# A change to a kernel

A Trainium2 kernel in raw Bass. Each change is traced through the code before it is run; then its result is given, and at the end why.

## The inputs

From the reference program:

~~~python
D_MODEL = 1024
BATCH = 1
SEQ = 1024
DEPTH = 2
GRID_W = 64
CTX_LEN = 256
HEAD_DIM = 64
ROPE_THETA = 10000.0
NORM_EPS = 1e-6
Q_BLOCK = 128
A_HEADS = 4
A_KV_HEADS = 2
B_HEADS = 4
B_QK_DIM = 32
B_V_DIM = 2 * B_QK_DIM
C_HEADS = 8
C_HEAD = 64
C_WIDTH = C_HEADS * C_HEAD
C_DECAY_LORA = 64
C_ICL_LORA = 64
C_GATE_LORA = 128
N_DIR = 2
C_GN_EPS = 64e-5
A_Q = A_HEADS * HEAD_DIM
A_KV = A_KV_HEADS * HEAD_DIM
B_Q = B_HEADS * 2 * B_QK_DIM
B_V = B_HEADS * B_V_DIM
C_SLICE = 3 * C_WIDTH + N_DIR * C_DECAY_LORA + N_DIR * C_ICL_LORA + C_GATE_LORA
IN_SPLITS = (A_Q, A_Q + A_KV, A_Q + 2 * A_KV, A_Q + 2 * A_KV + B_Q, A_Q + 2 * A_KV + 2 * B_Q, A_Q + 2 * A_KV + 2 * B_Q + B_V)
IN_WIDTH = A_Q + 2 * A_KV + 2 * B_Q + B_V + C_SLICE
MIX_WIDTH = A_HEADS * HEAD_DIM + B_HEADS * B_V_DIM + C_WIDTH
N_GROUPS = 4
EXPERTS_PER_GROUP = 8
N_EXPERTS = N_GROUPS * EXPERTS_PER_GROUP
TOP_K = 2
EXPERT_FF = 512
EXPERT_BLOCK = 128
~~~

The reference program's inputs, by name, type and shape:

~~~text
x: float32 [1, 1024, 1024]
c: float32 [1, 1024]
ctx: float32 [1, 256, 1024]
c_ctx: float32 [1024]
w_mod: float32 [2, 1024, 6144]
b_mod: float32 [2, 6144]
g_mix: float32 [2, 1024]
g_ffn: float32 [2, 1024]
w_in: float32 [2, 1024, 3200]
a_q_gain: float32 [2, 64]
a_k_gain: float32 [2, 64]
b_lq1: float32 [2, 32]
b_lk1: float32 [2, 32]
b_lq2: float32 [2, 32]
b_lk2: float32 [2, 32]
b_subln: float32 [2, 64]
c_mu: float32 [2, 1920]
c_w0: float32 [2, 2, 512]
c_w2: float32 [2, 2, 64, 512]
c_a0: float32 [2, 2, 512]
c_a2: float32 [2, 2, 64, 512]
c_g2: float32 [2, 128, 512]
c_k_k: float32 [2, 512]
c_k_a: float32 [2, 512]
c_r_k: float32 [2, 8, 64]
c_ln_w: float32 [2, 512]
c_ln_b: float32 [2, 512]
w_out: float32 [2, 1024, 1024]
r_w_group: float32 [2, 1024, 4]
r_b_group: float32 [2, 4]
r_w_expert: float32 [2, 1024, 32]
r_b_expert: float32 [2, 32]
e_w1: float32 [2, 32, 1024, 512]
e_w3: float32 [2, 32, 1024, 512]
e_w2: float32 [2, 32, 512, 1024]
g_final: float32 [1024]
~~~

## The kernel

This version passes the check below. Parts that the changes do not touch are left out, as marked.

~~~python
from contextlib import ExitStack, contextmanager
import numpy as np
import concourse.bass as bass
from concourse import mybir
F32 = mybir.dt.float32
I32 = mybir.dt.int32
U32 = mybir.dt.uint32
ALU = mybir.AluOpType
ACT = mybir.ActivationFunctionType
AX = mybir.AxisListType
ds = bass.ds
P = 128
D = 1024
DT = D // P
DEPTH = 2
# ... lines 16 to 18 left out
NT = TOK // P
CT = CTX // P
# ... lines 21 to 23 left out
HD = 64
A_Q, A_KV, B_Q, B_V = 256, 128, 256, 256
ATT = A_Q + 2 * A_KV + 2 * B_Q + B_V
CW = 512
CH = 8
# ... lines 29 to 32 left out
NG, EPG, NE, FF = 4, 8, 32, 512
# ... lines 34 to 41 left out
BLOCKS = [sum(-(-sum(int(c, 16) for c in g) // 4) for g in o) for o in ORDER]
# ... lines 43 to 48 left out
TRIO = 3
OVER = -(-max(most_over(layer) for layer in range(DEPTH)) // TRIO) * TRIO
NB = max(BLOCKS) + OVER
C = 64
# ... lines 53 to 64 left out
def phase(nc):
    sems = []
    with ExitStack() as ctx:
        def sb(name, shape, dt=F32):
            return ctx.enter_context(nc.sbuf_tensor(nc_name(name), shape, dt))
        def sem(name):
            s = nc.alloc_semaphore(nc_name(name))
            sems.append(s)
            return s
# ... lines 74 to 77 left out
def nc_name(name):
    _names[name] = _names.get(name, 0) + 1
    return f"{name}_{_names[name]}"
def rows(ap, start, n=P):
    return ap[ds(start, n), :]
def rope_tables():
    def table(dim):
# ... lines 85 to 94 left out
    cb, sb = table(32)
    return np.concatenate([np.tile(ca, 6), np.tile(cb, 16), np.tile(sa, 6), np.tile(sb, 16)], -1)
ROPE_W = 6 * 64 + 16 * 32
def scan_constants():
    i = np.arange(C)
    before = [i[:, None] < i[None, :], i[:, None] > i[None, :]]
# ... lines 101 to 111 left out
    while n < C:
        up = (i[:, None] // (2 * n) == i[None, :] // (2 * n)) & (i[:, None] // n != i[None, :] // n)
        levels.append(np.concatenate([(up & before[1 - z]).astype(np.float32) for z in range(NZ)], 0))
        n *= 2
# ... lines 116 to 125 stand in the diff
        self.qkT = nc.dram_tensor("s_qkT", [A_Q + A_KV + 2 * B_Q, TOK], F32).ap()
        self.v = nc.dram_tensor("s_v", [TOK, A_KV + B_V], F32).ap()
        self.y = nc.dram_tensor("s_y", [TOK, D], F32).ap()
# ... lines 129 to 133 left out
def modulation_phase(nc, net, ps):
# ... lines 135 to 139 left out
    ins = net.ins
    with phase(nc) as (sb, sem):
# ... lines 142 to 149 left out
        w_used, added, stored = (sem(n) for n in ("w_used", "added", "stored"))
        chunk = lambda t, layer, c: t[32 * (c % QC):32 * (c % QC) + 2, layer, c // QC, :]
        def store(eng, layer, first):
# ... lines 153 to 159 stand in the diff
                sp.dma_start(cond[:, 1, :], ins["c_ctx"].rearrange("(p t) -> p t", t=DT)).then_inc(cond_in, 16)
                for n in range(DEPTH * DT):
                    layer, t = n // DT, n % DT
                    if n >= WB:
                        sp.wait_ge(w_used, n - WB + 1)
                    src = ins["w_mod"][layer].rearrange("(p t) n -> p t n", t=DT)[:, t, :]
                    sp.dma_start(wt[n % WB][:], src).then_inc(w_in[n % WB], 16)
                for layer in range(DEPTH):
                    store(sp, layer, 0)
            @block.scalar
            def _(act_e):
                act_e.wait_ge(cond_in, 32)
                act_e.activation(sig[:], cond[:], ACT.Sigmoid).then_inc(sig_done, 1)
                for layer in range(DEPTH):
                    for c in range(NCH):
                        src = ins["b_mod"][layer][c * NW:(c + 1) * NW].partition_broadcast(2)
                        act_e.dma_start(chunk(bias, layer, c), src).then_inc(b_in, 16)
                for layer in range(DEPTH):
                    store(act_e, layer, 1)
                act_e.wait_ge(stored, DEPTH * NCH * 16)
            @block.vector
            def _(dve):
                dve.wait_ge(sig_done, 1)
                dve.tensor_tensor(act[:].rearrange("p t j -> p j t"), cond[:], sig[:], ALU.mult).then_inc(act_done, 1)
                dve.wait_ge(b_in, DEPTH * NCH * 16)
                for layer in range(DEPTH):
                    dve.wait_ge(w_used, (layer + 1) * DT)
                    for c in range(NCH):
                        q = slice(32 * (c % QC), 32 * (c % QC) + 2)
                        dve.tensor_tensor(chunk(res, layer, c), ps[q, layer * NBK + c // QC, :], chunk(bias, layer, c),
                                          ALU.add).then_inc(added, 1)
            @block.tensor
            def _(pe):
                pe.wait_ge(act_done, 1)
                for n in range(DEPTH * DT):
                    layer, t = n // DT, n % DT
                    pe.wait_ge(w_in[n % WB], (n // WB + 1) * 16)
                    for c in range(NCH):
                        q = slice(32 * (c % QC), 32 * (c % QC) + 2)
                        mm = pe.matmul(ps[q, layer * NBK + c // QC, :], act[:, t, :], wt[n % WB][:, c * NW:(c + 1) * NW],
                                       start=(t == 0), stop=(t == DT - 1))
                    mm.then_inc(w_used, 1)
# ... lines 202 to 212 left out
def input_projection_phase(nc, net, ps, layer):
    ins = net.ins
    LAST = 2 * NT
    SHIFTED = ((0, 112), (112, P - 1))
    with phase(nc) as (sb, sem):
        ident = sb("ident", [P, P])
# ... lines 219 to 235 left out
        small, st, qst = sb("small", [P, 4]), sb("st", [P, 4, CH]), sb("qst", [P, 2, 3, 6])
# ... lines 237 to 242 left out
        square = sq[:, 0:A_Q + A_KV]
        ident_in, c_in, half_set = (sem(n) for n in ("ident_in", "c_in", "half_set"))
# ... lines 245 to 247 left out
        x_in, x_used, sq_done, mean_done, root_done, h_done = (
            sem(n) for n in ("x_in", "x_used", "sq_done", "mean_done", "root_done", "h_done"))
# ... lines 250 to 276 left out
        with nc.Block() as block:
            @block.sync
            def _(sp):
                def load_x(t):
# ... lines 281 to 283 left out
                    sp.dma_start(x[:], stream_rows(net, layer, seg, n)).then_inc(x_in, 16)
                def load_mod(j):
                    m = net.mod[layer][j]
                    sp.dma_start(G[:, j, :], m[D:2 * D].partition_broadcast(P)).then_inc(g_in[j], 16)
# ... lines 288 to 301 left out
                def load_prev(j):
# ... lines 303 to 307 left out
                    before = ins["k_zero"] if j in (0, CT) else po[(j - 1) % 3][P - 1:P, :]
# ... lines 309 to 337 left out
                def load_rope(a):
# ... lines 339 to 342 left out
                    table = ins["k_rope"].rearrange("t (j w) -> t j w", j=2)
# ... lines 344 to 350 left out
                def store_qk(a):
                    sp.wait_ge(qk_done, 2 * (a + 1))
                    dst = net.qkT.rearrange("(b p) t -> p b t", p=P)[:, :, a * P:(a + 1) * P]
# ... lines 354 to 394 left out
            def _(pool):
# ... lines 396 to 456 left out
            def _(act):
# ... lines 458 to 520 left out
            def _(dve):
# ... lines 522 to 564 left out
                def directions(j):
# ... lines 566 to 575 left out
                    for z in range(NZ):
                        dve.tensor_tensor(k_out[:, z, :], k_out[:, z, :], K(j), ALU.add)
                        last = dve.scalar_tensor_tensor(b_out[:, z, :], a_out[:], -1.0, pre[:, 2 + z, :],
# ... lines 579 to 600 left out
                def rope_a(a):
# ... lines 602 to 606 left out
                    last = dve.tensor_tensor(heads, heads, qst[:, a % 2, 2, :].unsqueeze(2).broadcast_to([P, 6, HD]),
                                             ALU.mult)
                    if a >= CT:
# ... lines 610 to 619 left out
                        last = dve.tensor_tensor(qk[:, A], qk[:, A], turned[:, A], ALU.add)
# ... lines 621 to 645 left out
            def _(pe):
                pe.wait_ge(ident_in, 16)
                def project(i, c):
                    if not 0 <= i < LAST or c >= len(chunks(i)):
                        return
                    _, n = chunks(i)[c]
# ... lines 652 to 732 left out
HEADS = 8
GROUPS = 4
# ... lines 735 to 738 left out
def attention_phase(nc, net, ps, layer):
    ins = net.ins
# ... lines 741 to 744 left out
    with phase(nc) as (sb, sem):
        ident = sb("ident", [P, P])
# ... lines 747 to 763 left out
        yo = sb("yo", [P, HEADS * HD])
# ... lines 765 to 768 left out
        c_in, v_in, lam_ready, lam_exp, half_set = (
            sem(n) for n in ("c_in", "v_in", "lam_ready", "lam_exp", "half_set"))
        k_in, q_in = [sem(f"k_in{g}") for g in range(GROUPS)], [sem(f"q_in{b}") for b in range(2)]
        pool_step = sem("pool_step")
        scores, max_done, exp_done, comb_done = (
# ... lines 774 to 786 left out
        class Part:
# ... lines 788 to 802 left out
            def bank(self, par, first, g, place):
                w = 2 * self.nc + 1
                if g < 0:
                    before = -w
                elif first:
                    before = g * w - (w - self.nc) * (g > 0)
                else:
                    before = g * w + (g > 1)
# ... lines 811 to 825 left out
        with nc.Block() as block:
            @block.sync
            def _(sp):
# ... lines 829 to 860 left out
            def _(pool):
                for j, src in enumerate(("b_lq1", "b_lq2", "b_lk1", "b_lk2")):
                    pool.dma_start(lam_in[:, j, :], ins[src][layer].partition_broadcast(P)).then_inc(c_in, 16)
                gain = ins["b_subln"][layer].partition_broadcast(P).unsqueeze(1).broadcast_to([P, 4, HD])
                pool.dma_start(sub_gain[:], gain).then_inc(c_in, 16)
                pool.memset(minus_half[:], -0.5).then_inc(half_set, 1)
                pool.wait_ge(half_set, 1)
                pool.wait_ge(k_in[0], 16 * 8)
                pool.dma_start(V[:], net.v.rearrange("(t p) n -> p t n", p=P)).then_inc(v_in, 16)
                for pt in PARTS:
                    def y_rms(i):
                        pool.wait_ge(y_mean, pt.tiles(i) + 1)
                        pool.sem_inc(pool_step, 1)
                        pool.tensor_tensor(yst[:, 2, :], yst[:, 1, :], minus_half[:, 0:4], ALU.pow).then_inc(y_root, 1)
                    def tile(i, par, first, last, nth):
                        if not first:
                            y_rms(i - 1)
                        if last:
                            y_rms(i)
                    tiles(pool, pt.n, tile)
# ... lines 881 to 1103 left out
def scan_phase(nc, net, ps, layer):
    ins = net.ins
    PAIR = 2
    TOP = LEVELS - 1
    PAIRS = (NC_CTX + NC_LAT) // PAIR
    net.ahead = ExitStack()
    net.w_out = net.ahead.enter_context(nc.sbuf_tensor(nc_name("w_out"), [P, DT, D], F32))
    net.w_route = net.ahead.enter_context(nc.sbuf_tensor(nc_name("w_route"), [P, DT, NG + NE], F32))
    with phase(nc) as (sb, sem):
        ahead_in = sem("ahead_in")
        ident = sb("ident", [P, P])
# ... lines 1115 to 1118 left out
        ones = sb("ones", [P, 1])
# ... lines 1120 to 1128 left out
        Ym, T, TT = (sb(n, [P, PAIR, CH, C]) for n in ("Ym", "T", "TT"))
        inv = [sb(f"inv{b}", [P, PAIR, CH, C]) for b in range(2)]
        X = sb("X", [P, CH, C])
        state = sb("state", [P, 2, CH, C])
        yo = sb("yo", [P, PAIR, CW])
# ... lines 1134 to 1139 left out
        c_in, ones_set, cums, ends, exps, end_exp, scaled = (
            sem(n) for n in ("c_in", "ones_set", "cums", "ends", "exps", "end_exp", "scaled"))
# ... lines 1142 to 1155 left out
        def steps(eng, step):
# ... lines 1157 to 1162 left out
        with nc.Block() as block:
            @block.sync
            def _(sp):
# ... lines 1166 to 1226 left out
            def _(pool):
                pool.memset(ones[:], 1.0).then_inc(ones_set, 1)
                pool.memset(state[:, 0], 0.0).then_inc(ones_set, 1)
                if layer == 0:
                    pool.memset(zero[:], 0.0).then_inc(zero_set, 1)
                    pool.wait_ge(zero_set, 1)
                    pieces = 0
                    for b in range(min(BLOCKS), NB):
                        if (b - min(BLOCKS)) % 3 == 0:
                            pool.wait_ge(top_done, min(PAIRS, (b - min(BLOCKS)) // 3 + 1) * PAIR)
                        for c in range(D // CW):
                            pool.dma_start(net.ye[b * P:(b + 1) * P, c * CW:(c + 1) * CW], zero[:]
                                           ).then_inc(ye_clear, 16)
                            pieces += 1
                    pool.wait_ge(ye_clear, 16 * pieces)
            @block.scalar
            def _(act):
                act.wait_ge(c_in, 96)
                def step(i, ahead, behind, par, nth):
                    k = i + 1
                    c0 = (i - 1) * PAIR
                    def exp(j, kind):
                        act.wait_ge(cums, i * 4 + (2 * j + kind + 1))
                        dst = kbt[par] if kind else rat
                        act.activation(by_half(dst, j), ps[:, 2 * kind:2 * kind + 2, :].rearrange(
                            "p z (h d) -> p z h d", d=HD), ACT.Exp).then_inc(exps, 1)
                    def end():
# ... lines 1254 to 1301 left out
            def _(dve):
# ... lines 1303 to 1382 left out
            def _(pe):
                pe.wait_ge(c_in, 96)
                pe.wait_ge(ones_set, 2)
                def step(i, ahead, behind, par, nth):
# ... lines 1387 to 1401 left out
                    def end():
# ... lines 1403 to 1554 left out
def mix_output_phase(nc, net, ps, layer):
    ins = net.ins
# ... lines 1557 to 1560 left out
    with phase(nc) as (sb, sem):
        ident = sb("ident", [P, P])
# ... lines 1563 to 1570 left out
        ysq, xg, fs = sb("ysq", [P, CW]), sb("xg", [P, D]), sb("fs", [P, D])
        yT, fT = sb("yT", [P, DT, P]), sb("fT", [P, DT, P])
        st, small = sb("st", [P, 5, CH]), sb("small", [P, 4])
        ident_in, ln_in, mod_in = sem("ident_in"), sem("ln_in"), sem("mod_in")
        yd_in, gb_in, ya_in, x_in = ([sem(f"{s}{b}") for b in range(2)] for s in ("yd_in", "gb_in", "ya_in", "x_in"))
# ... lines 1576 to 1586 left out
        with nc.Block() as block:
            @block.sync
            def _(sp):
# ... lines 1590 to 1617 left out
            def _(pool):
                bc = lambda ap: ap.partition_broadcast(P)
                pool.dma_start(lnw[:], bc(ins["c_ln_w"][layer])).then_inc(ln_in, 16)
                pool.dma_start(lnb[:], bc(ins["c_ln_b"][layer])).then_inc(ln_in, 16)
                for j in reversed(range(conds)):
                    pool.dma_start(GA[:, j, :], bc(net.mod[layer][j][2 * D:3 * D])).then_inc(mod_in, 16)
                pool.dma_start(gain[:], bc(ins["g_ffn"][layer])).then_inc(mod_in, 16)
                for j in reversed(range(conds)):
                    pool.dma_start(G[:, j, :], bc(net.mod[layer][j][4 * D:5 * D])).then_inc(mod_in, 16)
                    pool.dma_start(S[:, j, :], bc(net.mod[layer][j][3 * D:4 * D])).then_inc(mod_in, 16)
            @block.scalar
            def _(act):
# ... lines 1630 to 1669 left out
            def _(dve):
# ... lines 1671 to 1711 left out
                def norm_y(t):
# ... lines 1713 to 1731 left out
                    dve.sem_inc(y_read, 1)
                    dve.sem_inc(y_done, 1)
                def keep_logits(t):
                    dve.wait_ge(lg_ps, t + 1)
                    dve.tensor_copy(net.logits[:, T0 + t, :], ps[:, FB, 0:RW]).then_inc(lg_used, 1)
# ... lines 1737 to 1759 left out
            def _(pe):
# ... lines 1761 to 1802 left out
def expert_plan(layer):
    left = list(enumerate(ROOM[layer]))
    blocks, ranks, first_unit = [], [], {}
# ... lines 1806 to 1817 left out
    return blocks, ranks, [first_unit[r] for r in range(NE)]
def strips(block):
    out = []
    for p, lo, hi, _, _ in block:
# ... lines 1822 to 1826 left out
def expert_phase(nc, net, ps, layer):
    ins = net.ins
    HF = FF // P
    t0 = CT if layer == DEPTH - 1 else 0
    n = NT - t0
    blocks = expert_plan(layer)[0]
    K = len(blocks)
    NX = 3
    ROUND = 1.5 * 2.0 ** 23
# ... lines 1836 to 1847 stand in the diff
        ex = sb("ex", [P, 2, NT, NG + 1])
# ... lines 1849 to 1861 stand in the diff
        w3 = [sb(f"w3{b}", [P, DT, FF]) for b in range(3)]
        w2 = [sb(f"w2{b}", [P, HF, D]) for b in range(3)]
        xg = [sb(f"xg{b}", [P, D]) for b in range(NX)]
        xT = sb("xT", [P, DT, P])
# ... lines 1866 to 1879 stand in the diff
        w1_in = [sem(f"w1_in{b}") for b in range(3)]
        w3_in = [sem(f"w3_in{b}") for b in range(3)]
        w2_in = [sem(f"w2_in{b}") for b in range(3)]
        w1_free, w3_free, w2_free = sem("w1_free"), sem("w3_free"), sem("w2_free")
        x_in = [sem(f"x_in{b}") for b in range(NX)]
# ... lines 1885 to 1889 left out
        XB, UP, DN, TH = 0, 2, 4, 6
        def done_in(k):
            return sum(final for *_, final in blocks[k])
        def overflow(eng, block):
            used = eng.value_load(net.blocks[0:1, OVER:OVER + 1], min_val=0, max_val=OVER)
            with eng.Fori(0, OVER // TRIO) as g:
                with eng.If(g * TRIO < used):
                    for j in range(TRIO):
                        block(g * TRIO + j)
# ... lines 1899 to 1917 stand in the diff
                sp.sem_inc(ov_free, 1)
                sp.wait_ge(ids_done, 1)
                def load(w, name, e, done):
# ... lines 1921 to 1925 left out
                def load_in(e, s):
                    v = expert_at(e)
                    sp.wait_ge(w1_free, e + 1)
                    load(w1[s], "e_w1", v, w1_in[s])
                    sp.wait_ge(w3_free, e + 1)
                    load(w3[s], "e_w3", v, w3_in[s])
                def load_out(e, s):
                    v = expert_at(e)
# ... lines 1934 to 1940 stand in the diff
                load_in(NE - 1, (NE - 1) % 3)
                load_out(NE - 2, (NE - 2) % 3)
                load_out(NE - 1, (NE - 1) % 3)
# ... lines 1944 to 1954 left out
            def _(pool):
                pool.memset(ones[:], 1.0).then_inc(ones_set, 1)
                pool.wait_ge(table_done, 1)
                for k in range(K):
                    b = k % NX
                    if k >= NX:
                        pool.wait_ge(x_ps, k - NX + 1)
                    pool.sem_inc(pool_step, 1)
                    pool.indirect_dma_start(xg[b][:], None, net.f,
                                            bass.IndirectOffsetOnAxis(idx[:, k:k + 1], 0)
                                            ).then_inc(x_in[b], 16)
                def extra(i):
                    pool.wait_ge(x_ps, i + K)
                    pool.wait_ge(ov_idx, i + 1)
                    pool.sem_inc(pool_step, 1)
                    pool.indirect_dma_start(xg[0][:], None, net.f, bass.IndirectOffsetOnAxis(ov_row[:, 0:1], 0)
                                            ).then_inc(ov_x, 16)
                overflow(pool, extra)
            @block.scalar
            def _(act):
                act.wait_ge(diff_done, 1)
                act.activation(ex[:, 1, T], ex[:, 0, T], ACT.Exp).then_inc(exp_done, 1)
# ... lines 1977 to 1980 left out
                def sigmoid(k, experts):
                    act.wait_ge(up, k + 1)
                    if experts:
                        act.sem_inc(w3_free, experts)
# ... lines 1985 to 1987 left out
                def store(k, row0, b, free, experts, done):
                    act.wait_ge(down, k + 1)
                    if experts:
                        act.sem_inc(free, experts)
                    act.activation(yo[b][:], ps[:, DN:DN + 2, :], ACT.Copy).then_inc(y_done, 1)
                    act.wait_ge(y_done, k + 1)
                    act.dma_start(rows(net.ye, row0), yo[b][:]).then_inc(done, 16)
# ... lines 1995 to 2005 left out
                def extra(i):
# ... lines 2007 to 2010 left out
                    act.sem_inc(act_step, 1)
                overflow(act, extra)
            @block.vector
            def _(dve):
                wideE = lambda v: v.unsqueeze(1).broadcast_to([P, n, NE])
                gl, el = lg[:, T, 0:NG], lg[:, T, NG:]
                one, two = chosen[:, T, 0, :], chosen[:, T, 1, :]
                def along(v, width):
                    return v.unsqueeze(2).broadcast_to([P, n, width])
                def first_largest(v, order, best, work, out, width):
                    dve.tensor_reduce(top[:, best, T], v, AX.X, ALU.max)
                    dve.drain()
                    dve.tensor_tensor(work, v, along(top[:, best, T], width), ALU.is_equal)
                    dve.drain()
                    dve.tensor_tensor(work, work, order.unsqueeze(1).broadcast_to([P, n, width]), ALU.mult)
                    dve.drain()
                    dve.tensor_reduce(top[:, best + 1, T], work, AX.X, ALU.max)
# ... lines 2028 to 2035 stand in the diff
                dve.tensor_scalar(group[:, T], group[:, T], 1.0, BIG, ALU.subtract, ALU.mult)
                dve.drain()
                by_group = el.rearrange("p t (g e) -> p t g e", g=NG)
                dve.tensor_tensor(by_group, by_group, group[:, T].unsqueeze(3).broadcast_to([P, n, NG, EPG]), ALU.add)
# ... lines 2040 to 2044 left out
                dve.tensor_tensor(ex[:, 0, T, NG], top[:, 4, T], top[:, 2, T], ALU.subtract).then_inc(diff_done, 1)
                dve.tensor_tensor(both[:, T], one, two, ALU.add)
                dve.drain()
                dve.sem_inc(both_done, 1)
                dve.tensor_scalar(prior[:, t0, :], both[:, t0, :], 0.0, None, ALU.mult)
                for t in range(t0, NT - 1):
                    dve.drain()
                    dve.tensor_tensor(prior[:, t + 1, :], prior[:, t, :], both[:, t, :], ALU.add)
                dve.drain()
# ... lines 2054 to 2088 stand in the diff
                dve.tensor_scalar(base[:], base[:], ROUND, None, ALU.add)
                dve.drain()
                dve.tensor_scalar(base[:], base[:], ROUND, float(UNIT), ALU.subtract, ALU.mult)
                dve.drain()
                dve.tensor_scalar(cap[:], tmp[:], float(UNIT), None, ALU.mult)
# ... lines 2094 to 2103 left out
                dve.sem_inc(nov_done, 1)
                dve.wait_ge(novT_ps, 1)
                dve.tensor_copy(novT[:], ps[0:NE, 2, 0:P]).then_inc(novT_done, 1)
# ... lines 2107 to 2110 left out
                dve.wait_ge(ov_ps, 1)
# ... lines 2112 to 2128 left out
                dve.tensor_scalar(place_q[:, T], place_q[:, T], ROUND, None, ALU.add)
                dve.drain()
                dve.tensor_scalar(place_q[:, T], place_q[:, T], ROUND, None, ALU.subtract)
# ... lines 2132 to 2146 stand in the diff
                dve.tensor_reduce(blk[:, 0:OVER], over, AX.X, ALU.add)
                dve.tensor_copy(blk[:, OVER:OVER + 1], end[0:1, NE - 1:NE])
                dve.drain()
                dve.tensor_scalar(blk[:, 0:OVER], blk[:, 0:OVER], float(NE - 1), None, ALU.min)
# ... lines 2151 to 2156 left out
                dve.sem_inc(table_done, 1)
                dve.wait_ge(exp_done, 1)
# ... lines 2159 to 2182 left out
                def extra(i):
                    dve.tensor_copy(ov_row[:], idx[:, ds(i + K, 1)])
                    dve.drain()
                    dve.sem_inc(ov_idx, 1)
                    turn_x(i + K)
                    gated(i + K)
# ... lines 2189 to 2195 stand in the diff
                pe.matmul(ps[:, 0, 0:w_], before[:], both[:, T, :].rearrange("p t e -> p (t e)"), start=True, stop=False)
# ... lines 2197 to 2208 stand in the diff
                    for t in range(DT):
                        tr = pe.transpose(ps[:, XB + t // 4, (t % 4) * P:(t % 4 + 1) * P], x[:, t:D:DT], ident[:])
                    tr.then_inc(x_ps, 1)
# ... lines 2212 to 2234 left out
                pe.wait_ge(x_in[0], 16)
                turn_x(xg[0])
                for k in range(K):
# ... lines 2238 to 2247 left out
                    product(UP + 1, xT, w3, strips(blocks[k]), DT, slice(0, FF)).then_inc(up, 1)
                    if k + 1 < K:
                        pe.wait_ge(x_in[(k + 1) % NX], 16 * ((k + 1) // NX + 1))
# ... lines 2251 to 2256 left out
                def extra(i):
# ... lines 2258 to 2262 left out
                    product(UP + 1, xT, w3, whole, DT, slice(0, FF)).then_inc(up, 1)
# ... lines 2264 to 2270 left out
def combine_phase(nc, net, ps, layer):
    ins = net.ins
# ... lines 2273 to 2275 left out
    AHEAD, XB = 4, 3
    conds = 1 if last else 2
    with phase(nc) as (sb, sem):
# ... lines 2279 to 2284 left out
        small = [sb(f"small{b}", [P, 4]) for b in range(2)]
        y_in = [sem(f"y_in{b}") for b in range(AHEAD)]
        x_in, stored = ([sem(f"{s}{b}") for b in range(XB)] for s in ("x_in", "stored"))
        c_in, y_read, summed, sq_done, var_done, root_done, o_done = (
            sem(s) for s in ("c_in", "y_read", "summed", "sq_done", "var_done", "root_done", "o_done"))
        row0 = lambda t: (T0 + t) * P
        result = (lambda t: x[t % XB]) if last else (lambda t: mix[t % XB])
        with nc.Block() as block:
            @block.sync
            def _(sp):
                for j in range(conds):
                    sp.dma_start(GA[:, j, :], net.mod[layer][j][5 * D:6 * D].partition_broadcast(P)).then_inc(c_in, 16)
                if last:
                    sp.dma_start(gain[:], ins["g_final"].partition_broadcast(P)).then_inc(c_in, 16)
                for t in range(n):
                    if t >= XB:
                        sp.wait_ge(summed, t - XB + 1)
                        if last:
                            sp.wait_ge(stored[t % XB], 16 * (t // XB))
                    sp.dma_start(x[t % XB][:], rows(net.x, row0(t))).then_inc(x_in[t % XB], 16)
            @block.gpsimd
            def _(pool):
                for t in range(n):
                    if t >= AHEAD:
                        pool.wait_ge(y_read, t - AHEAD + 1)
                    for j in range(2):
                        pool.indirect_dma_start(y[t % AHEAD][j][:], None, net.ye,
                                                bass.IndirectOffsetOnAxis(net.row[:, T0 + t, j:j + 1], 0)
                                                ).then_inc(y_in[t % AHEAD], 16)
            @block.scalar
            def _(act):
                def store(t):
                    act.wait_ge(o_done if last else summed, t + 1)
                    dst = rows(net.out[0], t * P) if last else rows(net.x, row0(t))
                    act.dma_start(dst, result(t)[:]).then_inc(stored[t % XB], 16)
                for t in range(n + 1):
                    if last and t < n:
                        act.wait_ge(summed, t + 1)
                        act.activation(junk[:], mix[t % XB][:], ACT.Square, accum_out=small[t % 2][:, 0:1]
                                       ).then_inc(sq_done, 1)
                        act.wait_ge(var_done, t + 1)
                        act.activation(small[t % 2][:, 2:3], small[t % 2][:, 1:2], ACT.Sqrt).then_inc(root_done, 1)
                    if t > 0:
                        store(t - 1)
                for b in range(XB):
                    act.wait_ge(stored[b], 16 * ((n + XB - 1 - b) // XB))
            @block.vector
            def _(dve):
                def add(t):
# ... lines 2334 to 2343 left out
                    if t == 0:
                        dve.wait_ge(c_in, 16 * (conds + last))
                    dve.tensor_tensor(m[:], m[:], GA[:, j, :], ALU.mult)
                    dve.drain()
                    dve.wait_ge(x_in[t % XB], 16 * (t // XB + 1))
# ... lines 2349 to 2370 left out
def constants():
    tri, mask, levels = scan_constants()
    i = np.arange(P)
    return {
# ... lines 2375 to 2377 left out
        "k_tri": tri, "k_mask": mask, "k_levels": levels,
        "k_before": (i[:, None] < i[None, :]).astype(np.float32),
        "k_rev": np.concatenate([NG - np.arange(NG), NE - np.arange(NE)]).astype(np.float32),
# ... lines 2381 to 2386 stand in the diff
                           np.float32),
        "k_j_row": np.arange(OVER).astype(np.float32),
        "k_before_e": (np.arange(NE)[:, None] < np.arange(NE)[None, :]).astype(np.float32),
    }
def build(nc, ins, out):
    net = Net(nc, ins, out)
    with (nc.psum_tensor("ps", [P, 8, 512], F32) as ps_t, nc.sbuf_tensor("logits", [P, NT, NG + NE], F32) as logits,
          nc.sbuf_tensor("gate", [P, NT, 2], F32) as gate, nc.sbuf_tensor("row", [P, NT, 2], U32) as row,
# ... lines 2395 to 2406 stand in the diff
    import concourse.bacc as bacc
    from concourse.bass_utils import run_bass_kernel_spmd
    nc = bacc.Bacc("TRN2", target_bir_lowering=False, num_devices=1)
    arrays, ins = {}, {}
    for name, a in {**{n: inputs[n] for n in INPUTS}, **constants()}.items():
        a = np.ascontiguousarray(a)
        arrays[f"in_{name}"] = a
        ins[name] = nc.dram_tensor(f"in_{name}", a.shape, mybir.dt.from_np(a.dtype), kind="ExternalInput").ap()
# ... lines 2415 to 2417 left out
~~~

## The check

Each version is built for the chip and then run in the instruction-level simulator with its race detector on. The run must end, and the outputs must be finite and agree with the reference within bounds. A version can fail by a data race, a semaphore race, a deadlock, NaN or inf, wrong values, a read of memory that it has not written, or a refusal by the build. The simulator fills memory that was never written with NaN and refuses most reads of bytes that still belong to an earlier tile.

## Change 1, to the kernel above

~~~diff
--- before.py
+++ after.py
@@ -116,10 +116,14 @@
     lv = np.stack(levels, 1).reshape(NZ * C, -1)
     return tri.reshape(NZ * C, -1), mask.reshape(P, -1), lv
 LEVELS = 6
+TABLES = {"ident": [P, P], "before": [P, P], "before_e": [NE, NE], "rev": [P, NG + NE], "br": [P, DEPTH, NG + NE],
+          "e_row": [P, NE], "m_row": [P, NT], "j_row": [1, OVER], "iota": [P, P], "token": [P, NT], "e_col": [NE, 1],
+          "pos_row": [NE, DEPTH, NE], "room_row": [NE, DEPTH, NE]}
 class Net:
     def __init__(self, nc, ins, out):
         self.ins = ins
         self.out = out
+        self.table = {}
         self.x = nc.dram_tensor("s_x", [TOK, D], F32).ap()
         self.mod = nc.dram_tensor("s_mod", [DEPTH, 2, 6 * D], F32).ap()
         self.hT = nc.dram_tensor("s_hT", [NT, P, D], F32).ap()
@@ -153,7 +157,29 @@
             for c in range(first, NCH, 2):
                 eng.wait_ge(added, layer * NCH + c + 1)
                 eng.dma_start(net.mod[layer][:, c * NW:(c + 1) * NW], chunk(res, layer, c)).then_inc(stored, 16)
+        k = net.table
+        k_in = sem("k_in")
         with nc.Block() as block:
+            @block.gpsimd
+            def _(pool):
+                pool.dma_start(k["ident"][:], ins["k_ident"]).then_inc(k_in, 16)
+                pool.dma_start(k["before"][:], ins["k_before"]).then_inc(k_in, 16)
+                pool.dma_start(k["before_e"][:], ins["k_before_e"]).then_inc(k_in, 16)
+                pool.dma_start(k["rev"][:], ins["k_rev"].partition_broadcast(P)).then_inc(k_in, 16)
+                pool.dma_start(k["e_row"][:], ins["k_e_row"].partition_broadcast(P)).then_inc(k_in, 16)
+                pool.dma_start(k["m_row"][:], ins["k_m_row"].partition_broadcast(P)).then_inc(k_in, 16)
+                pool.dma_start(k["j_row"][:], ins["k_j_row"].partition_broadcast(1)).then_inc(k_in, 16)
+                pool.dma_start(k["iota"][:], ins["k_iota"].partition_broadcast(P)).then_inc(k_in, 16)
+                pool.dma_start(k["token"][:], ins["k_token"]).then_inc(k_in, 16)
+                pool.dma_start(k["e_col"][:], ins["k_e_col"]).then_inc(k_in, 16)
+                for layer in range(DEPTH):
+                    br = k["br"][:, layer]
+                    pool.dma_start(br[:, 0:NG], ins["r_b_group"][layer].partition_broadcast(P)).then_inc(k_in, 16)
+                    pool.dma_start(br[:, NG:], ins["r_b_expert"][layer].partition_broadcast(P)).then_inc(k_in, 16)
+                    pool.dma_start(k["pos_row"][:, layer], ins["k_pos"][layer].partition_broadcast(NE)).then_inc(k_in, 16)
+                    pool.dma_start(k["room_row"][:, layer], ins["k_room"][layer].partition_broadcast(NE)
+                                   ).then_inc(k_in, 16)
+                pool.wait_ge(k_in, 16 * (10 + 4 * DEPTH))
             @block.sync
             def _(sp):
                 sp.dma_start(cond[:, 0, :], ins["c"].rearrange("o (p t) -> p (o t)", t=DT)).then_inc(cond_in, 16)
@@ -1836,12 +1862,13 @@
     BIG = 1e30
     T = slice(t0, NT)
     with phase(nc) as (sb, sem):
-        ident, before, ones = sb("ident", [P, P]), sb("before", [P, P]), sb("ones", [P, P])
-        before_e = sb("before_e", [NE, NE])
-        e_row, m_row, pos_row = sb("e_row", [P, NE]), sb("m_row", [P, NT]), sb("pos_row", [1, NE])
-        room_row = sb("room_row", [P, NE])
-        j_row = sb("j_row", [1, OVER])
-        br, rev = sb("br", [P, NG + NE]), sb("rev", [P, NG + NE])
+        ident, before, before_e, rev, e_row, m_row, j_row, iota, token, e_col = (
+            net.table[s] for s in ("ident", "before", "before_e", "rev", "e_row", "m_row", "j_row", "iota", "token",
+                                   "e_col"))
+        br, pos_row, room_row = (net.table[s][:, layer] for s in ("br", "pos_row", "room_row"))
+        ones = sb("ones", [P, P])
+        key_col, rank_col, code_col = sb("key_col", [NE, 1]), sb("rank_col", [NE, 1]), sb("code_col", [NE, 1])
+        at_pos, at_rank, square = sb("at_pos", [NE, NE]), sb("at_rank", [NE, NE]), sb("square", [NE, NE])
         lg = sb("lg", [P, NT, NG + NE])
         chosen = sb("chosen", [P, NT, 2, NE])
         group = sb("group", [P, NT, NG])
@@ -1849,13 +1876,12 @@
         top = sb("top", [P, 6, NT])
         both, prior = sb("both", [P, NT, NE]), sb("prior", [P, NT, NE])
         nth, wide = sb("nth", [P, NT, NE]), sb("wide", [P, NT, NE])
-        count, key, rank, cap, base, tmp, nov, shift, end = (
-            sb(s, [P, NE]) for s in ("count", "key", "rank", "cap", "base", "tmp", "nov", "shift", "end"))
+        count, key, cap, base, tmp, nov, shift, end = (
+            sb(s, [P, NE]) for s in ("count", "key", "cap", "base", "tmp", "nov", "shift", "end"))
         novT = sb("novT", [NE, P])
-        blk = sb("blk", [1, OVER + 1 + NE])
+        blk = sb("blk", [1, OVER + 1])
         rowf = sb("rowf", [P, NT, 2])
         place_q, place_m = sb("place_q", [P, NT, 2]), sb("place_m", [P, NT, 2])
-        iota, token = sb("iota", [P, P]), sb("token", [P, NT])
         idx = sb("idx", [P, NB], I32)
         ov_row = sb("ov_row", [P, 1], I32)
         w1 = [sb(f"w1{b}", [P, DT, FF]) for b in range(3)]
@@ -1866,14 +1892,14 @@
         sg, h = sb("sg", [P, FF]), sb("h", [P, FF])
         hT = sb("hT", [P, HF, P])
         yo = [sb(f"yo{b}", [P, D]) for b in range(2)]
-        grid = xg[0][:].rearrange("p (a b) -> p a b", b=NE)
         room = xg[1][:, 0:NE * NT].rearrange("p (a b) -> p a b", b=NT)
         over = xT[:].rearrange("p t n -> p (t n)")[0:1, 0:OVER * NE].rearrange("p (a b) -> p a b", b=NE)
         in_block = lambda i: xg[i // DT][:, (i % DT) * P:(i % DT + 1) * P]
         of_block = lambda i: yo[i // 16][:, (i % 16) * 64:(i % 16) * 64 + NB]
-        t_in, r_in, diff_done, exp_done = sem("t_in"), sem("r_in"), sem("diff_done"), sem("exp_done")
-        c_in, both_done, prior_done, nth_ps, nov_done, novT_ps, novT_done, ov_ps, ids_done = (
-            sem(s) for s in ("c_in", "both_done", "prior_done", "nth_ps", "nov_done", "novT_ps", "novT_done", "ov_ps",
+        diff_done, exp_done = sem("diff_done"), sem("exp_done")
+        at_pos_done, ids_ps, code_done, code_ps = (sem(s) for s in ("at_pos_done", "ids_ps", "code_done", "code_ps"))
+        both_done, prior_done, nth_ps, nov_done, novT_ps, novT_done, ov_ps, ids_done = (
+            sem(s) for s in ("both_done", "prior_done", "nth_ps", "nov_done", "novT_ps", "novT_done", "ov_ps",
                              "ids_done"))
         ones_set, hot_done, table_ps, table_done = (
             sem(s) for s in ("ones_set", "hot_done", "table_ps", "table_done"))
@@ -1899,19 +1925,6 @@
         with nc.Block() as block:
             @block.sync
             def _(sp):
-                sp.dma_start(ident[:], ins["k_ident"]).then_inc(c_in, 16)
-                sp.dma_start(br[:, 0:NG], ins["r_b_group"][layer].partition_broadcast(P)).then_inc(r_in, 16)
-                sp.dma_start(br[:, NG:], ins["r_b_expert"][layer].partition_broadcast(P)).then_inc(r_in, 16)
-                sp.dma_start(rev[:], ins["k_rev"].partition_broadcast(P)).then_inc(r_in, 16)
-                sp.dma_start(before[:], ins["k_before"]).then_inc(c_in, 16)
-                sp.dma_start(before_e[:], ins["k_before_e"]).then_inc(c_in, 16)
-                sp.dma_start(e_row[:], ins["k_e_row"].partition_broadcast(P)).then_inc(c_in, 16)
-                sp.dma_start(m_row[:], ins["k_m_row"].partition_broadcast(P)).then_inc(c_in, 16)
-                sp.dma_start(pos_row[:], ins["k_pos"][layer].partition_broadcast(1)).then_inc(c_in, 16)
-                sp.dma_start(j_row[:], ins["k_j_row"].partition_broadcast(1)).then_inc(c_in, 16)
-                sp.dma_start(room_row[:], ins["k_room"][layer].partition_broadcast(P)).then_inc(c_in, 16)
-                sp.dma_start(iota[:], ins["k_iota"].partition_broadcast(P)).then_inc(t_in, 16)
-                sp.dma_start(token[:], ins["k_token"]).then_inc(t_in, 16)
                 sp.sem_inc(w1_free, 3)
                 sp.sem_inc(w3_free, 3)
                 sp.sem_inc(w2_free, 3)
@@ -1934,7 +1947,13 @@
                     sp.wait_ge(w2_free, e + 1)
                     load(w2[s], "e_w2", v, w2_in[s])
                 load_in(0, 0)
-                with sp.Fori(0, (NE - 2) // 3) as i:
+                load_in(1, 1)
+                sp.wait_ge(x_in[0], 16)
+                load_out(0, 0)
+                for s in (1, 2):
+                    load_in(1 + s, (1 + s) % 3)
+                    load_out(s, s)
+                with sp.Fori(1, (NE - 2) // 3) as i:
                     for s in range(3):
                         load_in(i * 3 + (1 + s), (1 + s) % 3)
                         load_out(i * 3 + s, s)
@@ -2028,8 +2047,7 @@
                     dve.drain()
                     dve.tensor_tensor(out, work, along(top[:, best + 1, T], width), ALU.is_equal)
                     dve.drain()
-                dve.wait_ge(r_in, 48)
-                dve.tensor_tensor(lg[:, T], net.logits[:, T], br[:].unsqueeze(1).broadcast_to([P, n, NG + NE]), ALU.add)
+                dve.tensor_tensor(lg[:, T], net.logits[:, T], br.unsqueeze(1).broadcast_to([P, n, NG + NE]), ALU.add)
                 dve.drain()
                 first_largest(gl, rev[:, 0:NG], 0, wide[:, T, 0:NG], group[:, T], NG)
                 dve.tensor_tensor(ex[:, 0, T, 0:NG], gl, along(top[:, 0, T], NG), ALU.subtract)
@@ -2054,35 +2072,35 @@
                 dve.tensor_tensor(tmp[:], prior[:, NT - 1, :], both[:, NT - 1, :], ALU.add)
                 dve.drain()
                 dve.sem_inc(prior_done, 1)
-                dve.wait_ge(c_in, 128)
                 dve.wait_ge(nth_ps, 1)
                 dve.tensor_copy(count[:], ps[:, 1, 0:NE])
                 dve.tensor_copy(nth[:, T], ps[:, 0, 0:n * NE].rearrange("p (t e) -> p t e", e=NE))
                 dve.drain()
                 dve.scalar_tensor_tensor(key[:], count[:], float(NE), e_row[:], ALU.mult, ALU.subtract)
                 dve.drain()
-                dve.tensor_tensor(grid, key[:].unsqueeze(1).broadcast_to([P, NE, NE]),
-                                  key[:].unsqueeze(2).broadcast_to([P, NE, NE]), ALU.is_gt)
-                dve.drain()
-                dve.tensor_reduce(rank[:], grid, AX.X, ALU.add)
-                dve.drain()
-                one = grid[0:1]
-                dve.tensor_tensor(one, rank[0:1, :].unsqueeze(1).broadcast_to([1, NE, NE]),
-                                  pos_row[:].unsqueeze(2).broadcast_to([1, NE, NE]), ALU.is_equal)
-                dve.drain()
-                dve.tensor_tensor(one, one, e_row[0:1, :].unsqueeze(1).broadcast_to([1, NE, NE]), ALU.mult)
-                dve.drain()
-                dve.tensor_reduce(blk[:, OVER + 1:], one, AX.X, ALU.add)
-                dve.drain()
-                dve.tensor_copy(net.blocks[:, OVER + 1:], blk[:, OVER + 1:])
+                small = slice(0, NE)
+                dve.tensor_tensor(square[:], key[small], ident[small, 0:NE], ALU.mult)
+                dve.drain()
+                dve.tensor_reduce(key_col[:], square[:], AX.X, ALU.add)
+                dve.drain()
+                dve.tensor_scalar(square[:], key[small], key_col[:], None, ALU.is_gt)
+                dve.drain()
+                dve.tensor_reduce(rank_col[:], square[:], AX.X, ALU.add)
+                dve.drain()
+                dve.tensor_scalar(at_pos[:], pos_row, rank_col[:], None, ALU.is_equal).then_inc(at_pos_done, 1)
+                dve.tensor_scalar(at_rank[:], e_row[small], rank_col[:], None, ALU.is_equal)
+                dve.drain()
+                dve.tensor_tensor(at_rank[:], at_rank[:], room_row, ALU.mult)
+                dve.drain()
+                dve.tensor_reduce(code_col[:], at_rank[:], AX.X, ALU.add)
+                dve.drain()
+                dve.tensor_scalar(at_rank[:], ident[small, 0:NE], code_col[:], None, ALU.mult).then_inc(code_done, 1)
+                dve.wait_ge(ids_ps, 1)
+                dve.tensor_copy(net.blocks[:, OVER + 1:], ps[0:1, 4, 0:NE])
                 dve.drain()
                 dve.sem_inc(ids_done, 1)
-                dve.tensor_tensor(grid, rank[:].unsqueeze(2).broadcast_to([P, NE, NE]),
-                                  e_row[:].unsqueeze(1).broadcast_to([P, NE, NE]), ALU.is_equal)
-                dve.drain()
-                dve.tensor_tensor(grid, grid, room_row[:].unsqueeze(1).broadcast_to([P, NE, NE]), ALU.mult)
-                dve.drain()
-                dve.tensor_reduce(tmp[:], grid, AX.X, ALU.add)
+                dve.wait_ge(code_ps, 1)
+                dve.tensor_copy(tmp[:], ps[:, 5, 0:NE])
                 dve.drain()
                 dve.tensor_scalar(base[:], tmp[:], 1.0 / 16, -7.5 / 16, ALU.mult, ALU.add)
                 dve.drain()
@@ -2132,15 +2150,23 @@
                 dve.drain()
                 dve.scalar_tensor_tensor(place_m[:, T], place_q[:, T], float(-P), rowf[:, T], ALU.mult, ALU.add)
                 dve.drain()
-                dve.wait_ge(t_in, 32)
-                for t in range(t0, NT):
-                    for j in range(2):
-                        i = 2 * (t - t0) + j
-                        dve.tensor_scalar(in_block(i), iota[:], place_m[:, t, j:j + 1], None, ALU.is_equal)
-                        dve.tensor_scalar(of_block(i), iota[:, 0:NB], place_q[:, t, j:j + 1], token[:, t:t + 1],
-                                          ALU.is_equal, ALU.mult)
+                m_all, q_all = (v[:, T].rearrange("p t j -> p (t j)") for v in (place_m, place_q))
+                for i in range(0, 2 * n, DT):
+                    m = min(DT, 2 * n - i)
+                    dst = xg[i // DT][:, 0:m * P].rearrange("p (i q) -> p i q", q=P)
+                    dve.tensor_tensor(dst, iota[:].unsqueeze(1).broadcast_to([P, m, P]),
+                                      m_all[:, i:i + m].unsqueeze(2).broadcast_to([P, m, P]), ALU.is_equal)
+                    if i % 16 == 0:
+                        m = min(16, 2 * n - i)
+                        dst = yo[i // 16][:, 0:m * 64].rearrange("p (i q) -> p i q", q=64)[:, :, 0:NB]
+                        dve.tensor_tensor(dst, iota[:, 0:NB].unsqueeze(1).broadcast_to([P, m, NB]),
+                                          q_all[:, i:i + m].unsqueeze(2).broadcast_to([P, m, NB]), ALU.is_equal)
                         dve.drain()
-                        dve.sem_inc(hot_done, 1)
+                        tok = token[:, t0 + i // 2:t0 + (i + m) // 2].unsqueeze(2).broadcast_to([P, m // 2, 2 * 64])
+                        dst = yo[i // 16][:, 0:m * 64].rearrange("p (t q) -> p t q", q=2 * 64)
+                        dve.tensor_tensor(dst, dst, tok, ALU.mult)
+                    dve.drain()
+                    dve.sem_inc(hot_done, 1)
                 e3 = end[0:1, :].unsqueeze(1).broadcast_to([1, OVER, NE])
                 dve.tensor_tensor(over, e3, j_row[:].unsqueeze(2).broadcast_to([1, OVER, NE]), ALU.is_le)
                 dve.drain()
@@ -2189,7 +2215,6 @@
                 overflow(dve, extra)
             @block.tensor
             def _(pe):
-                pe.wait_ge(c_in, 128)
                 pe.wait_ge(ones_set, 1)
                 pe.wait_ge(both_done, 1)
                 w_ = n * NE
@@ -2197,12 +2222,17 @@
                 pe.wait_ge(prior_done, 1)
                 pe.matmul(ps[:, 0, 0:w_], ones[:], prior[:, T, :].rearrange("p t e -> p (t e)"), start=False, stop=True)
                 pe.matmul(ps[:, 1, 0:NE], ones[:], tmp[:], start=True, stop=True).then_inc(nth_ps, 1)
+                pe.wait_ge(at_pos_done, 1)
+                pe.matmul(ps[0:1, 4, 0:NE], e_col[:], at_pos[:], start=True, stop=True).then_inc(ids_ps, 1)
+                pe.wait_ge(code_done, 1)
+                pe.matmul(ps[:, 5, 0:NE], ones[0:NE, :], at_rank[:], start=True, stop=True).then_inc(code_ps, 1)
                 pe.wait_ge(nov_done, 1)
                 pe.transpose(ps[0:NE, 2, 0:P], nov[:], ident[:]).then_inc(novT_ps, 1)
                 pe.wait_ge(novT_done, 1)
                 pe.matmul(ps[:, 3, 0:NE], novT[:], before_e[:], start=True, stop=True).then_inc(ov_ps, 1)
                 for i in range(2 * n):
-                    pe.wait_ge(hot_done, i + 1)
+                    if i % DT == 0:
+                        pe.wait_ge(hot_done, i // DT + 1)
                     mm = pe.matmul(ps[:, 7, 0:NB], in_block(i), of_block(i), start=(i == 0), stop=(i == 2 * n - 1))
                 mm.then_inc(table_ps, 1)
                 def turn_x(x):
@@ -2381,6 +2411,7 @@
         "k_iota": np.arange(P).astype(np.float32),
         "k_token": (P * np.arange(NT)[None, :] + np.arange(P)[:, None]).astype(np.float32),
         "k_e_row": np.arange(NE).astype(np.float32),
+        "k_e_col": np.arange(NE).astype(np.float32)[:, None],
         "k_m_row": (P * np.arange(NT)).astype(np.float32),
         "k_pos": np.array([expert_plan(layer)[1] for layer in range(DEPTH)], np.float32),
         "k_room": np.array([[16 * u + c for u, c in zip(expert_plan(layer)[2], ROOM[layer])] for layer in range(DEPTH)],
@@ -2395,12 +2426,15 @@
           nc.sbuf_tensor("blocks", [1, OVER + 1 + NE], I32) as blocks):
         ps = ps_t[:]
         net.logits, net.gate, net.row, net.blocks = logits, gate, row, blocks
-        steps = [lambda: modulation_phase(nc, net, ps)]
-        for layer in range(DEPTH):
-            for f in LAYER_PHASES:
-                steps.append(lambda f=f, layer=layer: f(nc, net, ps, layer))
-        for s in steps:
-            s()
+        with ExitStack() as tables:
+            for name, shape in TABLES.items():
+                net.table[name] = tables.enter_context(nc.sbuf_tensor(nc_name("t_" + name), shape, F32))
+            run_phases(nc, net, ps)
+def run_phases(nc, net, ps):
+    modulation_phase(nc, net, ps)
+    for layer in range(DEPTH):
+        for stage in LAYER_PHASES:
+            stage(nc, net, ps, layer)
 LAYER_PHASES = [input_projection_phase, attention_phase, scan_phase,
                 mix_output_phase, expert_phase, combine_phase]
 def kernel(**inputs):
~~~

### Trace

1. Hunks in order.
- `TABLES` and `net.table`: thirteen long-lived SBUF names.
- `modulation_phase`: a gpsimd stream with 18 DMAs on `k_in`.
- `expert_phase` names: tables come from `net.table`; `key_col`, `rank_col`, `code_col`, `at_pos`, `at_rank`, `square` are new; `rank` and `grid` go; `blk` shrinks.
- Semaphores: `t_in`, `r_in`, `c_in` go; `at_pos_done`, `ids_ps`, `code_done`, `code_ps` come.
- SP: 13 loads go; the first trips of the weight loop are unrolled behind `x_in[0]`.
- DVE: rank and room code are computed on 32 partitions, reading PSUM banks 4 and 5; one-hot tables are built in batches in `xg` and `yo`.
- PE: two matmuls into banks 4 and 5; `hot_done` counts batches.
- `k_e_col`, and `build` opens the tables around `run_phases`.

2. Are the tables written before their readers, now that three waits are gone? The DMAs are ident, before, before_e, rev, e_row, m_row, j_row, iota, token, e_col (10), then br twice, pos_row and room_row for each of two layers (8). Total 18×16 = 288, equal to `16 * (10 + 4 * DEPTH)`. The pool stream cannot leave the modulation block before 288, and expert phases are separate later blocks. Only the full count means landed, as the Trainium skill's DMA page says, and this wait uses the full count. Every `TABLES` name has a writer, `br` in both column parts and both layers. Closed.

3. Do shapes agree? `k_e_col` is [32,1] and so is `e_col`; `k_pos[layer]` of 32 is broadcast to 32 partitions and lands in `pos_row[:, layer]`. The `ExitStack` surrounds all phases, so nothing is freed early. Growth is about 2.8 KiB per partition in every phase; the other phases' totals cannot be formed from the printed lines.

4. Does the new rank agree? The old form gave `rank[a]` = number of b with key[b] > key[a]. Now `square = key * ident` reduced along X leaves key[e] on partition e; `is_gt` with `key_col` then counts key[b] > key[e]. A drain lies between each write and its reader. Same rank.

5. Do the id list and room code agree? `at_pos[e, j]` is pos[j] == rank[e]; contracted with `e_col` over K = 32, out[0, j] is the expert at place j, as before. `at_rank[e, r]` times room, reduced, is room[rank[e]]; the diagonal under `ones[0:NE, :]` repeats it on 128 partitions. Operands are SBUF, outputs PSUM, and each has `start=True`. Values agree.

6. Can banks 4 and 5 collide? PE writes bank 4 after `at_pos_done`, bank 5 after `code_done`; DVE reads bank 4 after `ids_ps` and bank 5 after `code_ps`. Bank 4 is read while PE may write bank 5, a different bank. The down product (`DN = 4`) is issued after PE has passed `nov_done`, which DVE raises later than both copies and their drains. `tmp` is overwritten only after `nth_ps`, so the earlier matmul has read it. Closed.

7. Can SP hang on `sp.wait_ge(x_in[0], 16)`? The chain is ids_done → table → `table_done` → pool's gather k=0. None of it needs `load_out`. The second increment of `x_in[0]` (k=3) needs `x_ps >= 1`, which needs PE past `x_in[0] >= 16`, so the value 16 comes from one gather alone. Loads: in 0, 1, out 0, in 2, out 1, in 3, out 2; the loop i=1..9 gives in 4..30 and out 3..29; the tail gives in 31, out 30 and 31. For e=0..2 the free counts of 3 suffice; e=3 waits on compute, whose expert 0 weights are already issued. No cycle.

8. Batch counts. NT is 10 for 1280 tokens. Layer 0: n=10, 2n=20, i = 0, 8, 16, three `hot_done` increments; PE waits at 0, 8, 16 for 1, 2, 3. Layer 1: n=8, i = 0, 8, two increments. At i=0, `xg[0]` gets 8×128 columns, `in_block(0..7)`; at i=16, m=4 fills `xg[2]` columns 0..511. Correct.

9. The `yo` half at i=0: m=16. The first write goes to `rearrange("p (i q) -> p i q", q=64)[:, :, 0:NB]`, so each 64-column slot gets only columns 0..NB-1. The second instruction uses `yo[i // 16][:, 0:m * 64].rearrange("p (t q) -> p t q", q=2 * 64)` with no NB cut, as both source and destination: all 1024 columns. Who wrote columns NB..63 of each slot? Old code wrote `of_block(i)`, which is NB wide, and PE reads NB wide, so neither ever touched the gap. In this phase `yo` is a fresh `sb` tensor; its other printed writer is `store`, whose activation fills it much later, after `down`. No memset of `yo` is printed, and the pool stream in full sets only `ones`.

10. Is the gap empty, that is, NB = 64? `NB = max(BLOCKS) + OVER`, and the `ORDER` strings behind it are left out. Only NB ≤ 64 follows from the slot pitch, and `OVER` ≤ 32 from `over` fitting 1024 columns of `xT`. The explicit `0:NB` cut inside 64-wide slots indicates NB below 64. With NB = 50, say, 14 columns per slot, 224 in all, would be multiplied unwritten on all partitions.

11. Does the garbage reach a result? It is multiplied in place and PE reads `of_block(i)`, columns 0..NB-1, so values would stay right. The read itself, however, is of bytes that `yo` has not written under that name: NaN where untouched, an earlier phase's bytes otherwise. At i=16, m=4 does the same over 256 columns of `yo[1]`.

12. Other order in that part: a drain sits between the `is_equal` write and the multiply, and another before `hot_done`. `tok` for i=0 is `token[:, t0:t0+8]`, 8 tiles of 128 columns, matching two j per tile; i=16 takes tiles 8 and 9. Sound.

13. Weighing: ordering, banks, counts and values hold. The one fault is the token multiply over slot columns NB..63, met in layer 0 on every schedule if NB < 64. The forecast is a read of unwritten memory, with doubt about the exact NB and about earlier finite bytes at those addresses.

Verdict before the run: it reads memory that it has not written, or goes out of bounds (chance of passing: 33 in 100).

### Result

The version read memory that it had not written, or went out of bounds.

~~~text
RuntimeError: Attempt to read data for sbuf tensor yo0_1 (id: 197) accessed memory that's potentially conflicting with
  - state_1 (line 69, 
~~~

## Trying a fix

Step 9 found this: the refused read of `yo0_1` is the token multiply over slot columns NB..63. There some of the bytes still belong to `state_1`, whose cut entry names line 69, the `sb` allocation. A repair can define those columns first; widening `is_equal` to 64 does so.

~~~diff
--- before.py
+++ after.py
@@ -2159,7 +2159,7 @@
                     if i % 16 == 0:
                         m = min(16, 2 * n - i)
-                        dst = yo[i // 16][:, 0:m * 64].rearrange("p (i q) -> p i q", q=64)[:, :, 0:NB]
-                        dve.tensor_tensor(dst, iota[:, 0:NB].unsqueeze(1).broadcast_to([P, m, NB]),
-                                          q_all[:, i:i + m].unsqueeze(2).broadcast_to([P, m, NB]), ALU.is_equal)
+                        dst = yo[i // 16][:, 0:m * 64].rearrange("p (i q) -> p i q", q=64)
+                        dve.tensor_tensor(dst, iota[:, 0:64].unsqueeze(1).broadcast_to([P, m, 64]),
+                                          q_all[:, i:i + m].unsqueeze(2).broadcast_to([P, m, 64]), ALU.is_equal)
                         dve.drain()
                         tok = token[:, t0 + i // 2:t0 + (i + m) // 2].unsqueeze(2).broadcast_to([P, m // 2, 2 * 64])
~~~

The comparison now writes all m * 64 columns that the multiply reads after the drain. `iota` has 128 columns and `yo` 1024, so m = 16 and m = 4 both fit, with no new space or semaphore count. PE still reads NB columns per slot, so the values stay. The batches in `xg` write every column read. The remaining doubt is a later fault in the new matmuls or the unrolled loads, hidden because the run stopped here. Chance of passing: 88 in 100.

The patched version passed the check.

The run confirms that writing all 64 columns of each slot before the multiply is enough; the patched version was not run on a chip. This cures the fault: the columns that the multiply reads now have a writer in this phase, with a drain between. It adds no wait and keeps the batching, but the comparison now also fills columns that PE never reads. The printed code shows no other place to mend.

## Why change 1 failed

The rule is the check's own: most reads of bytes that still belong to an earlier tile are refused. Before the change, `ALU.is_equal, ALU.mult` ran as one instruction per `of_block(i)`, NB wide, so no separate instruction read the comparison back and nothing read the gap. After it, the comparison is written NB wide per slot and the multiply reads all 64 columns. By the code a chip would not be harmed: the product is elementwise, PE reads only `of_block(i)`, and `store` later overwrites all of `yo`. On a chip: not run.

The trace in hindsight. The forecast was right. Step 9 decided it: it set the NB-wide write beside the 64-wide multiply and found no other writer. Two side remarks are false, and neither bears on the forecast. Step 2 counts three waits gone; the diff removes four, on three semaphores: `r_in` and `t_in` once each, and `c_in` on both DVE and PE. Step 3's growth of 2.8 KiB in every phase does not hold for `expert_phase`, which gives up its own copies of most tables and grows by about 0.5 KiB. Recounted: 18 DMAs and 288, the loop's loads 4 to 30 and 29 as its last `load_out`, three and two `hot_done` batches, 1024 and 256 columns. Step 10 rested on left-out lines for NB; its 50 and 224 were an example, and 16 × 14 is 224. The runs settle that NB is below 64, since at 64 the failing version's comparison would already have written every column that the multiply reads. The failing run also settles step 11's alternative for the first half of `yo`: the bytes still belonged to an earlier tile. Apart from those two remarks, the patched version's pass agrees with steps 2 to 8 under the check: no second fault showed behind the first.

To carry over. When per-slot instructions are batched into one over padded slots, compare the columns that each instruction reads with the columns that earlier instructions have written in that tile, padding included, even where no later reader uses them.
